# A change to a kernel

A Trainium2 kernel in raw Bass. Each change is traced through the code before it is run; then its result is given, and at the end why.

## The inputs

From the reference program:

~~~python
D_MODEL = 1024
BATCH = 1
SEQ = 1024
DEPTH = 1
N_MIXERS = 2
N_LAYERS_A = (DEPTH + N_MIXERS - 1) // N_MIXERS
N_LAYERS_B = DEPTH // N_MIXERS
N_META = 16
D_RNN = D_MODEL
N_LRU_BLOCKS = 4
LRU_BLOCK = D_RNN // N_LRU_BLOCKS
CONV_WIDTH = 4
LRU_C = 8.0
HEAD_DIM = 64
N_Q_HEADS = D_MODEL // HEAD_DIM
N_KV_HEADS = 4
Q_PER_KV = N_Q_HEADS // N_KV_HEADS
WINDOW = 128
QKV_WIDTH = (N_Q_HEADS + 2 * N_KV_HEADS) * HEAD_DIM
N_BUCKETS = 32
MAX_EXACT = N_BUCKETS // 2
MAX_DISTANCE = WINDOW
N_EXPERTS = 64
TOP_K = 8
N_GROUPS = 8
TOPK_GROUPS = 4
D_EXPERT = 256
D_SHARED = 256
ROUTED_SCALE = 2.5
EXPERT_BLOCK = 256
ALPHA = (2 * DEPTH) ** 0.25
BETA = (8 * DEPTH) ** -0.25
LN_EPS = 1e-5
kernel_name = "hybrid_rglru_swa_sink_moe_deepnorm"
_drawn_inputs = setup_inputs
def setup_inputs(seed: int = 0) -> dict:
    key = jax.random.key(seed)
    ks = jax.random.split(key, 24)
    f32 = jnp.float32
    nrm = lambda k, s, sc: jax.random.normal(k, s, f32) * sc
    u = jax.random.uniform(ks[8], (N_LAYERS_A, D_RNN), f32, minval=0.9, maxval=0.999)
    s8 = u ** (1.0 / LRU_C)
    a_param = jnp.log(s8) - jnp.log1p(-s8)
    return {
        "x": nrm(ks[0], (BATCH, SEQ, D_MODEL), 1.0),
        "meta_tokens": nrm(ks[1], (N_META, D_MODEL), 1.0),
        "rg_w_in": nrm(ks[2], (N_LAYERS_A, D_MODEL, 2 * D_RNN), D_MODEL ** -0.5),
        "rg_b_in": nrm(ks[3], (N_LAYERS_A, 2 * D_RNN), 0.01),
        "rg_conv_w": nrm(ks[4], (N_LAYERS_A, CONV_WIDTH, D_RNN), CONV_WIDTH ** -0.5),
        "rg_conv_b": nrm(ks[5], (N_LAYERS_A, D_RNN), 0.01),
        "rg_w_gates": nrm(ks[6], (N_LAYERS_A, N_LRU_BLOCKS, LRU_BLOCK, 2 * LRU_BLOCK), LRU_BLOCK ** -0.5),
        "rg_b_gates": nrm(ks[7], (N_LAYERS_A, N_LRU_BLOCKS, 2 * LRU_BLOCK), 0.01),
        "rg_a_param": a_param,
        "rg_w_out": nrm(ks[9], (N_LAYERS_A, D_RNN, D_MODEL), D_RNN ** -0.5 * BETA),
        "attn_w_qkv": nrm(ks[10], (N_LAYERS_B, D_MODEL, QKV_WIDTH), D_MODEL ** -0.5),
        "attn_sinks": nrm(ks[11], (N_LAYERS_B, N_Q_HEADS), 1.0),
        "attn_w_o": nrm(ks[12], (N_LAYERS_B, N_Q_HEADS * HEAD_DIM, D_MODEL), (N_Q_HEADS * HEAD_DIM) ** -0.5 * BETA),
        "rel_bias_table": nrm(ks[13], (N_BUCKETS, N_Q_HEADS), 0.5),
        "ln_gain": 1.0 + nrm(ks[14], (DEPTH, 2, D_MODEL), 0.02),
        "ln_bias": nrm(ks[15], (DEPTH, 2, D_MODEL), 0.02),
        "router_w": nrm(ks[16], (DEPTH, D_MODEL, N_EXPERTS), D_MODEL ** -0.5),
        "router_bias": nrm(ks[17], (DEPTH, N_EXPERTS), 0.01),
        "expert_w_gu": nrm(ks[18], (DEPTH, N_EXPERTS, D_MODEL, 2 * D_EXPERT), D_MODEL ** -0.5),
        "expert_w_down": nrm(ks[19], (DEPTH, N_EXPERTS, D_EXPERT, D_MODEL), D_EXPERT ** -0.5 * BETA),
        "shared_w_gu": nrm(ks[20], (DEPTH, D_MODEL, 2 * D_SHARED), D_MODEL ** -0.5),
        "shared_w_down": nrm(ks[21], (DEPTH, D_SHARED, D_MODEL), D_SHARED ** -0.5 * BETA),
    }
def setup_inputs(seed=0):
    import zlib
    import numpy as np
    out = dict(_drawn_inputs(seed))
    spreads = {}
    factors = {'rg_b_gates': 16.76}
    for name, (base, spread) in spreads.items():
        noise = np.random.default_rng([zlib.crc32(name.encode()), seed]).standard_normal(out[name].shape)
        drawn = base * np.exp(spread * noise) if base else spread * noise
        out[name] = __import__('jax').numpy.asarray(drawn.astype(out[name].dtype))
    for name, factor in factors.items():
        out[name] = (out[name] * factor).astype(out[name].dtype)
    return out
~~~

## The kernel

This version passes the check below. Parts that the changes do not touch are left out, as marked.

~~~python
import concourse.bass as bass
import numpy as np
from concourse import mybir
from concourse.alu_op_type import AluOpType as ALU
ACT = mybir.ActivationFunctionType
AX = mybir.AxisListType.X
F32 = mybir.dt.float32
F32R = mybir.dt.float32r
BF16 = mybir.dt.bfloat16
I32 = mybir.dt.int32
U32 = mybir.dt.uint32
P = 128
D = 1024
KT = D // P
N_META = 16
SEQ = 1024
L = N_META + SEQ
CHUNK = 348
LP = 3 * CHUNK
TILES = -(-L // P)
ROWS = [min(P, L - i * P) for i in range(TILES)]
LRU_BLOCKS = 4
LB = D // LRU_BLOCKS
LT = LB // P
CONV = 4
LRU_C = 8.0
EARLY = KT - LT
AHEAD = 2
E = 64
TOP_K = 8
GROUPS = 8
GSIZE = E // GROUPS
TOP_GROUPS = 4
F = 256
FT = F // P
ROUTED_SCALE = 2.5
ALPHA = 2.0 ** 0.25
LN_EPS = 1e-5
BIG = 3e38
SQ = 32
NQ = P // SQ
QD = D // NQ
REST = (36, 0)
BLOCK = tuple(P + r for r in REST)
GB = tuple(-(-n // SQ) for n in BLOCK)
LO = 64
assert max(REST) <= LO
# ... lines 48 to 54 stand in the diff
assert GB[0] + (MORE_MAX - 1) * NQ <= SLOTS
HALF = E // 2
# ... lines 57 to 63 left out
DOWNS = tuple(4 if r else 2 for r in REST)
# ... lines 65 to 67 left out
C_BIN, C_CW, C_CB, C_BG, C_AP = 0, 16, 48, 56, 72
# ... lines 69 to 73 left out
    def at(self, name, offset, shape, dtype):
        return self.nc.alloc_sbuf_tensor_at(name, list(shape), dtype, offset=self.base + offset)
class Chain:
    def __init__(self, eng, sem):
        self.eng, self.sem, self.n = eng, sem, 0
    def step(self, ins):
        self.n += 1
        ins.then_inc(self.sem, 1)
        self.eng.wait_ge(self.sem, self.n)
# ... lines 83 to 86 left out
def build(nc, hT, h_rows, w_in, chan, w_gates, w_out, ln, router_w, router_b, w_gu, w_down,
          sh_gu, sh_down, out):
    m = SbufMap(nc)
    sem = lambda name: nc.alloc_semaphore(name)
    bank = nc.alloc_psum_tensor("bank", [P, 8, 512], F32)
    h1_rows = nc.dram_tensor("h1_rows", (L, D), F32).ap()
    h1_quarters = h1_rows.rearrange("t (q f) -> (t q) f", q=NQ)
    expert_list = nc.dram_tensor("expert_list", (LIST, 2), F32).ap()
    routed_rows = nc.dram_tensor("routed_rows", (ALL_ROWS, D), F32).ap()
    sched_dram = nc.dram_tensor("sched_dram", (P, 4), I32).ap()
# ... lines 97 to 101 left out
    iota_e = m.at("iota_e", o + 1280, [P, E], F32)
# ... lines 103 to 105 left out
    rank_f = m.at("rank_f", o + 1824, [P, 2, TOP_K], F32)
    pick = m.at("pick", o + 1600, [P, 2, 6], F32)
    block_id = m.at("block_id", o + 2112, [P, 1], F32)
    block_id_i = m.at("block_id_i", o + 2144, [P, 1], I32)
# ... lines 110 to 116 stand in the diff
    par = m.at("par", o + 5056, [P, C_N], F32)
    lru_coef = m.at("lru_coef", o + 5376, [P, 2, KT], F32)
    sp_tmp = m.at("sp_tmp", o + 5440, [P, 4, KT], F32)
    stats = m.at("stats", o + 5568, [P, 2, 6], F32)
    mv = m.at("mv", o + 5632, [P, 2], F32)
    rstd = m.at("rstd", o + 5664, [P, 2], F32)
    mask = m.at("mask", o + 5696, [P, E], BF16)
# ... lines 124 to 128 left out
    from_row = [m.at(f"from_row{j}", o + 5312 + 32 * j, [P, 6], I32) for j in range(2)]
# ... lines 130 to 156 left out
    h_in = m.at("h_in", 83200, [P, D], F32)
    hot = m.at("hot", 87296, [P, TOP_K, E], F32)
    picked = m.at("picked", 89344, [P, TOP_K, E], F32)
    ln_b = m.at("ln_b", 91392, [P, 2, D], F32)
    rw = m.at("rw", 209600, [P, KT, E], F32)
    scores = m.at("scores", o + 1024, [P, E], F32)
    choice = m.at("choice", 66432, [P, E], F32)
    top_of = m.at("top_of", 66176, [P, GROUPS, 8], F32)
    small = m.at("small", 211648, [P, 10, 8], F32)
    idx_u = m.at("idx_u", 211968, [P, 2, 8], U32)
    ghot = m.at("ghot", 212032, [P, TOP_GROUPS, GROUPS], F32)
    expert = m.at("expert", 212160, [P, TOP_K], F32)
    h1T = m.at("h1T", 132992, [P, KT, LP], F32)
    h1 = m.at("h1", 166432, [P, TILES, D], F32)
# ... lines 171 to 178 left out
    lists = m.at("lists", 66816, [P, LINE, 2], F32)
# ... lines 180 to 189 left out
    sched_i = m.at("sched_i", 127776, [P, 6], I32)
    ranked = m.at("ranked", 127808, [P, 5, E], F32)
    ranked_i = m.at("ranked_i", 127808, [P, 5, E], I32)
# ... lines 193 to 216 left out
    dve_step = sem("dve_step")
# ... lines 218 to 222 left out
    z_hi_ready, z_lo_ready = sem("z_hi_ready"), sem("z_lo_ready")
    dve_steps, pool_n = [], [0]
    cols = lambda i: slice(i * P, i * P + ROWS[i])
# ... lines 226 to 248 left out
    with nc.Block() as block:
# ... lines 250 to 289 left out
        def _(pool):
# ... lines 291 to 307 left out
            s.step(pool.iota(block_id_i[:, :], pattern=[[1, 1]], base=0, channel_multiplier=1))
# ... lines 309 to 314 stand in the diff
            pool.memset(blank[:, :], 0.0).then_inc(blank_ready, 1)
# ... lines 316 to 461 left out
        def _(dve):
            s = Chain(dve, dve_step)
            dve.wait_ge(pool_step, 1)
            for k in range(KT):
                dve.wait_ge(hT_hi_ready, k + 1)
                dve.tensor_tensor(hT_lo[:, k, :], hT_raw[:, k, :], hT_hi[:, k, :].bitcast(F32),
                                  ALU.subtract).then_inc(hT_lo_ready, 1)
            dve.wait_ge(places_ready, 1)
            dve.tensor_scalar(lane_i[:, :], block_id_i[:, :], 2, 3, ALU.logical_shift_right,
# ... lines 471 to 482 stand in the diff
            v = sp_tmp[:, 3, :]
# ... lines 484 to 539 left out
            dve_steps.append(s.n)
# ... lines 541 to 548 stand in the diff
    h1_stored = sem("h1_stored")
    place_ready, listed = sem("place_ready"), sem("listed")
    pool_steps = pool_n[0]
    sh_loaded = sem("sh_loaded")
# ... lines 553 to 558 stand in the diff
    from_ready, of_step, of_ready = sem("from_ready"), sem("of_step"), sem("of_ready")
# ... lines 560 to 567 left out
    def loads(i, j):
# ... lines 569 to 575 stand in the diff
    y_rest_ready = sem("y_rest_ready")
    sp_pass, pool_pass, pe_pass = sem("sp_pass"), sem("pool_pass"), sem("pe_pass")
    dve_pass = sem("dve_pass")
    def blocks_to_run(eng):
# ... lines 580 to 585 stand in the diff
            for b in range(2):
# ... lines 587 to 589 left out
    with nc.Block() as block:
        @block.sync
        def _(sp):
            for i, r in enumerate(ROWS):
                if i == TILES - 1:
                    sp.wait_ge(z_lo_ready, AHEAD + TILES)
# ... lines 596 to 600 left out
                if i == 0:
                    sp.dma_start(ln_b[:, :, :], ln[0:2, :].unsqueeze(0).to_broadcast([P, 2, D])
                                 ).then_inc(b_loaded, 16)
                    sp.dma_start(rw[:, :, :], router_w.rearrange("(k p) e -> p k e", p=P)
                                 ).then_inc(b_loaded, 16)
                    sp.dma_start(rbias[:, :], router_b.to_broadcast([P, E])).then_inc(b_loaded, 16)
                if i >= 1:
                    sp.wait_ge(norm_ready, i)
                    sp.dma_start(h1_rows[cols(i - 1), :], h1[0:ROWS[i - 1], i - 1, :]
                                 ).then_inc(h1_stored, 16)
# ... lines 611 to 623 stand in the diff
                             w_gu[bass.ds(e, 1), :, f].rearrange("o p k c -> p (o k) c")
                             ).then_inc(wgu_loaded[j % 2][f], 16)
            def load_wd(i, j):
                e = of_block(sp, i + j, 1, E - 1)
# ... lines 628 to 642 stand in the diff
                         ).then_inc(sdn_loaded, 16)
            sp.dma_start(ln_f[:, :, :], ln[2:4, :].unsqueeze(0).to_broadcast([P, 2, D])
                         ).then_inc(lnf_loaded, 16)
# ... lines 646 to 651 stand in the diff
# ... lines 652 to 658 left out
        def _(pool):
            s = Chain(pool, pool_step)
            s.n = pool_steps
            pool.memset(h1T[:, :, L:LP], 0.0).then_inc(z_clear, 1)
            pool.wait_ge(list_cleared, 16)
            def enlist(i):
                r = ROWS[i]
                pool.wait_ge(place_ready, i + 1)
                for j in range(TOP_K):
                    pool.indirect_dma_start(
# ... lines 669 to 690 stand in the diff
# ... lines 691 to 693 left out
                for g in range(GB[b]):
                    pool.indirect_dma_start(
# ... lines 696 to 702 stand in the diff
            fetch(0, 0)
            fetch(0, 1)
# ... lines 705 to 710 stand in the diff
# ... lines 711 to 719 left out
                for half, r in enumerate((P, REST[b])[0:STORES[b]]):
                    pool.indirect_dma_start(
# ... lines 722 to 724 left out
                        in_=ysb[b][0:r, half, :], in_offset=None, compute_op=ALU.add
# ... lines 726 to 741 stand in the diff
                if i == 0:
                    pe.wait_ge(consts_ready, 1)
                if i:
                    pe.wait_ge(h1T_moved, i)
                for k in range(KT):
                    mm = pe.transpose(bank[:, 4 + k // 4, (k % 4) * P:(k % 4) * P + r],
                                      h1[0:r, i, k * P:(k + 1) * P], ident[0:r, 0:r])
                mm.then_inc(turned, 1)
            def logits(i):
                r = ROWS[i]
                pe.wait_ge(h1T_moved, i + 1)
                if i == 0:
                    pe.wait_ge(b_loaded, 48)
                if i >= 2:
                    pe.wait_ge(rank_read, i - 1)
                for k in range(KT):
                    mm = pe.matmul(bank[0:r, 6 + i % 2, 0:E], h1T[:, k, cols(i)], rw[:, k, :],
                                   start=(k == 0), stop=(k == KT - 1))
                mm.then_inc(logits_ready, 1)
            def rank(i):
                r = ROWS[i]
                pe.wait_ge(mask_ready, i + 1)
                pe.matmul(bank[0:r, 6 + i % 2, E:2 * E], ones[:, 0:r], cum[:, i % 2, :],
                          start=True, stop=False)
                pe.matmul(bank[0:r, 6 + i % 2, E:2 * E], tri[0:r, 0:r], mask[0:r, :],
                          start=False, stop=True).then_inc(rank_ready, 1)
            def shared_up(f, half, c):
                if f and c == 0:
                    pe.wait_ge((sh_act, sh_ready)[half], f)
                for k in range(KT):
                    mm = pe.matmul(bank[:, 3 * half + c, 0:CHUNK],
                                   sgu[:, k, half * F + f * P:half * F + (f + 1) * P],
                                   h1T[:, k, c * CHUNK:(c + 1) * CHUNK],
# ... lines 775 to 814 stand in the diff
                pe.sem_inc(pe_pass, 1)
                for f in range(FT):
                    pe.wait_ge(wgu_loaded[b][f], loads(i, j))
                    pe.sem_inc(pe_pass, 1)
                    pe.wait_ge(hid_ready, (i + j) * FT + f + 1)
                    for half in range(2):
                        c = half * P
                        for k in range(KT):
                            mm = pe.matmul(bank[:, 2 * f + half, 0:BLOCK[b]],
# ... lines 824 to 826 left out
            def down(i, j):
                t, b = i + j, j % 2
                for k in range(FT):
# ... lines 830 to 834 left out
                    for c in range(2):
# ... lines 836 to 841 left out
                        if last:
                            mm.then_inc(down_done, 1)
                    for c in range(2 if REST[b] else 0):
# ... lines 845 to 848 left out
                        mm = pe.matmul(bank[:, 6 + c, :], hid_hi[b][:, k, P:2 * P], w[c][1],
                                       start=False, stop=last)
# ... lines 851 to 856 stand in the diff
                down(i, j)
        @block.scalar
        def _(act):
            def split_z(i):
                r = ROWS[i]
                if i >= 2:
                    act.wait_ge(mix_ready, i - 1)
# ... lines 864 to 905 stand in the diff
                for k in range(FT):
# ... lines 907 to 923 left out
        def _(dve):
            s = Chain(dve, dve_step)
            s.n = dve_steps[-1]
            def split_z(i):
                r = ROWS[i]
                k = slice(EARLY if i < AHEAD else 0, KT)
                dve.wait_ge(z_hi_ready, AHEAD + i + 1)
                dve.tensor_tensor(z_lo[i % 2][:, k, 0:r], zT[:, k, cols(i)],
                                  z_hi[i % 2][:, k, 0:r].bitcast(F32), ALU.subtract
                                  ).then_inc(z_lo_ready, 1)
            def norm_begin(i):
                r = ROWS[i]
                dve.wait_ge(mix_ready, i + 1)
                dve.wait_ge(h_loaded, 16 * (i + 1))
# ... lines 938 to 961 stand in the diff
                for g in range(GROUPS):
                    ins = dve.max(top_of[0:r, g, :], choice[0:r, g * GSIZE:(g + 1) * GSIZE])
# ... lines 964 to 992 stand in the diff
                s.step(dve.reciprocal(sm(8)[:, 2:3], sm(8)[:, 1:2]))
# ... lines 994 to 1002 stand in the diff
                dve.tensor_tensor(
                    picked[0:r, :, :], hot[0:r, :, :],
                    bank[0:r, 6 + i % 2, E:2 * E].unsqueeze(1).to_broadcast([r, TOP_K, E]),
                    ALU.mult).then_inc(rank_read, 1)
                dve.wait_ge(rank_read, i + 1)
                if i + 1 < TILES:
                    s.step(dve.tensor_tensor(cum[:, (i + 1) % 2, :], cum[:, i % 2, :],
                                             mask[:, :], ALU.add))
                s.step(dve.tensor_reduce(small[0:r, 9, :], picked[0:r, :, :], AX, ALU.add))
                low, high = rank_i[0:r, 0, :], rank_i[0:r, 1, :]
                s.step(dve.tensor_scalar(rank_f[0:r, 0, :], small[0:r, 9, :], BLOCK[0] - 0.5,
                                         float(SKIP), ALU.is_gt, ALU.mult))
# ... lines 1015 to 1049 stand in the diff
                                     ALU.subtract).then_inc(sched_ready, 1)
            dve.wait_ge(sched_ready, 1)
            for g in range(0, E, 8):
                s.step(dve.max(srt[:, g:g + 8], key))
                if g + 8 < E:
                    s.step(dve.match_replace(key, srt[:, g:g + 8], key, -BIG))
# ... lines 1056 to 1096 stand in the diff
                                    (y_act, 1), (y_dve, YS[1]), (ysb_free, 1), (hid_ready, FT)):
                dve.sem_inc(done_sem, count)
# ... lines 1099 to 1114 stand in the diff
                dve.wait_ge(of_step, t * 2 + 1)
# ... lines 1116 to 1119 left out
            def turn(i, j):
                b = j % 2
                dve.wait_ge(gathered[b], loads(i, j) * GB[b])
                dve.transpose(xT[b][:, :, :].rearrange("p k (g a) -> p k g a", a=SQ),
                              xg[b][:, :, :].rearrange("p g (k c) -> p k g c", c=SQ)
                              ).then_inc(xT_ready, 1)
            def hidden(i, j, f):
# ... lines 1127 to 1135 left out
                dve.wait_ge(hid_step, t * 2 * FT + 2 * f + 2)
                low = dve.tensor_tensor(hid_lo[b][:, f, :], hid[:, f, 0:P],
                                        hid_hi[b][:, f, 0:P].bitcast(F32), ALU.subtract)
                if REST[b]:
                    low = dve.tensor_tensor(hid_hi[b][:, f, P + LO:P + LO + REST[b]],
# ... lines 1141 to 1152 stand in the diff
            turn(0, 0)
# ... lines 1154 to 1161 stand in the diff
                    dve.wait_ge(wd_hi_ready, t * FT + k + 1)
# ... lines 1163 to 1191 left out
    sh_down_done, sh_read, summed = sem("sh_down_done"), sem("sh_read"), sem("summed")
# ... lines 1193 to 1311 left out
~~~

## The check

Each version is built for the chip and then run in the instruction-level simulator with its race detector on. The run must end, and the outputs must be finite and agree with the reference within bounds. A version can fail by a data race, a semaphore race, a deadlock, NaN or inf, wrong values, a read of memory that it has not written, or a refusal by the build. The simulator fills memory that was never written with NaN and refuses most reads of bytes that still belong to an earlier tile.

## Change 1, to the kernel above

~~~diff
--- before.py
+++ after.py
@@ -48,7 +48,9 @@
 SLOTS = 36
 SKIP = GB[0] * SQ - BLOCK[0]
 MORE_MAX = -(-(L + SKIP - P) // P)
-LINE = (E + 1) * SLOTS
+COLS = E + 1
+LINE = COLS * SLOTS
+FIRST = GB[0] * COLS
 LIST = SQ * LINE
 LIST_COLS = LIST // P
 assert LIST % P == 0 and P == 4 * SQ and GB[1] == NQ
@@ -110,7 +112,9 @@
     lane_i = m.at("lane_i", o + 2464, [P, 1], I32)
     lane = m.at("lane", o + 2496, [P, 1], F32)
     of_pair = m.at("of_pair", o + 2528, [P, 4], F32)
-    pair = lambda k: of_pair[:, k:k + 1]
+    extra, eps = of_pair[:, 0:1], of_pair[:, 1:2]
+    nmean = m.at("nmean", o + 2240, [P, 2], F32)
+    sum_sq = m.at("sum_sq", o + 2272, [P, 1], F32)
     place = m.at("place", o + 2176, [P, TILES, TOP_K], I32)
     rbias = m.at("rbias", o + 2752, [P, E], F32)
     sched_row = m.at("sched_row", o + 3008, [1, 4 * P], I32)
@@ -309,6 +313,7 @@
             s.step(pool.tensor_copy(iota_e[:, :], iota_e_i[:, :]))
             s.step(pool.tensor_copy(block_id[:, :], block_id_i[:, :]))
             s.step(pool.memset(cum[:, 0, :], 0.0))
+            s.step(pool.memset(eps, LN_EPS))
             pool.iota(pads_i[:, :], pattern=[[1, LIST_COLS]], base=0,
                       channel_multiplier=LIST_COLS).then_inc(places_ready, 1)
             pool.memset(pads[:, :, 1], 0.0).then_inc(pads_ready, 1)
@@ -471,12 +476,7 @@
                               ALU.logical_shift_left)
             s.step(dve.tensor_scalar(pads_i[:, :], pads_i[:, :], 7, None, ALU.bitwise_and))
             s.step(dve.tensor_copy(lane[:, :], lane_i[:, :]))
-            s.step(dve.tensor_scalar(pair(0), block_id[:, :], -float(HALF), None, ALU.add))
-            s.step(dve.tensor_scalar(pair(1), block_id[:, :], HALF - 0.5, None, ALU.is_gt))
-            s.step(dve.tensor_scalar(pair(2), block_id[:, :], HALF - 0.5, None, ALU.is_lt))
-            s.step(dve.tensor_scalar(pair(3), pair(1), float(E * SLOTS), None, ALU.mult))
-            s.step(dve.scalar_tensor_tensor(pair(2), block_id[:, :], float(HALF), pair(2),
-                                            ALU.add, ALU.mult))
+            s.step(dve.tensor_scalar(extra, block_id[:, :], -float(HALF), None, ALU.add))
             dve.tensor_scalar(pads[:, :, 0], pads_i[:, :], lane[:, 0:1], float(L), ALU.add,
                               ALU.add).then_inc(pads_ready, 1)
             a, e, r, q2 = par[:, C_AP:C_AP + KT], sp_tmp[:, 0, :], sp_tmp[:, 1, :], sp_tmp[:, 2, :]
@@ -541,8 +541,9 @@
     b_loaded = sem("b_loaded")
     h_loaded, h_used = sem("h_loaded"), sem("h_used")
     z_clear = sem("z_clear")
-    mix_ready, var_ready, std_ready = sem("mix_ready"), sem("var_ready"), sem("std_ready")
-    centred, norm_ready = sem("centred"), sem("norm_ready")
+    mix_ready, mean_ready, std_ready = sem("mix_ready"), sem("mean_ready"), sem("std_ready")
+    sum_ready, norm_ready = sem("sum_ready"), sem("norm_ready")
+    scores_read = sem("scores_read")
     turned, h1T_moved = sem("turned"), sem("h1T_moved")
     logits_ready, scores_ready = sem("logits_ready"), sem("scores_ready")
     mask_ready, rank_ready, rank_read = sem("mask_ready"), sem("rank_ready"), sem("rank_read")
@@ -553,6 +554,7 @@
     count_ready = sem("count_ready")
     sched_ready, sched_stored, sched_loaded = (sem("sched_ready"), sem("sched_stored"),
                                                sem("sched_loaded"))
+    first_ready = sem("first_ready")
     sh_up, sh_act, sh_ready = sem("sh_up"), sem("sh_act"), sem("sh_ready")
     hid_clear = sem("hid_clear")
     up_done, down_done = sem("up_done"), sem("down_done")
@@ -569,7 +571,7 @@
         return i * 8 + j // 2 * 16 + 16
     wgu_loaded = [[sem(f"wgu_loaded{j}_{f}") for f in range(FT)] for j in range(2)]
     wd_loaded = [sem(f"wd_loaded{j}") for j in range(2)]
-    lists_loaded = sem("lists_loaded")
+    lists_loaded, lists_rest_loaded = sem("lists_loaded"), sem("lists_rest_loaded")
     gathered = [sem(f"gathered{j}") for j in range(2)]
     wd_hi_ready, wd_lo_ready = sem("wd_hi_ready"), sem("wd_lo_ready")
     lnf_loaded, sdn_loaded = sem("lnf_loaded"), sem("sdn_loaded")
@@ -580,6 +582,9 @@
         return eng.value_load(sched_i[0:1, 4:5], min_val=E, max_val=T_MAX)
     def of_block(eng, t, what, top):
         return eng.value_load(sched_row[0:1, bass.ds(t * 2 + what, 1)], min_val=0, max_val=top)
+    def groups_of(eng, t, b):
+        at = of_block(eng, t, 0, (SLOTS - GB[b]) * COLS + E)
+        return lists[:, bass.ds(at, GB[b], COLS), :]
     def steps(eng):
         n = eng.value_load(sched_i[0:1, 5:6], min_val=E - 4, max_val=T_MAX - 4)
         with eng.Fori(0, n, 2) as i:
@@ -611,13 +616,7 @@
             i = TILES - 1
             sp.wait_ge(norm_ready, TILES)
             sp.dma_start(h1_rows[cols(i), :], h1[0:ROWS[i], i, :]).then_inc(h1_stored, 16)
-            sp.wait_ge(sched_ready, 3)
-            sp.dma_start(sched_dram, sched_i[:, 0:4]).then_inc(sched_stored, 16)
-            sp.wait_ge(sched_stored, 16)
-            sp.dma_start(sched_row[:, :], sched_dram.rearrange("(o b) c -> o (b c)", o=1)
-                         ).then_inc(sched_loaded, 16)
-            sp.wait_ge(sched_loaded, 16)
-            sp.wait_ge(listed, 16 * TILES * TOP_K)
+            sp.wait_ge(first_ready, 1)
             def load_wgu(i, j, f):
                 e = of_block(sp, i + j, 1, E - 1)
                 sp.dma_start(wgu[j % 2][:, f, :, :],
@@ -628,15 +627,16 @@
                 sp.dma_start(wd_raw[j % 2][:, :, :],
                              w_down[bass.ds(e, 1)].rearrange("o p k c -> p (o k) c")
                              ).then_inc(wd_loaded[j % 2], 16)
-            for q in range(NQ):
-                sp.dma_start(lists[q * SQ:(q + 1) * SQ, :, :],
-                             expert_list.rearrange("(a c) w -> a c w", a=SQ)
-                             ).then_inc(lists_loaded, 16)
             load_wgu(0, 0, 0)
             load_wgu(0, 0, 1)
             load_wd(0, 0)
             load_wgu(0, 1, 0)
             load_wgu(0, 1, 1)
+            sp.wait_ge(listed, 16 * TILES * TOP_K)
+            for q in range(NQ):
+                sp.dma_start(lists[q * SQ:(q + 1) * SQ, FIRST:, :],
+                             expert_list.rearrange("(a c) w -> a c w", a=SQ)[:, FIRST:, :]
+                             ).then_inc(lists_rest_loaded, 16)
             sp.wait_ge(sh_up, 2 * FT)
             load_wd(0, 1)
             sp.dma_start(sdn[:, :, :], sh_down.rearrange("(k p) c -> p k c", p=P)
@@ -646,6 +646,7 @@
             for f in range(FT):
                 sp.wait_ge(up_done, UPS + 2 * f + 2)
                 load_wgu(0, 2, f)
+            sp.wait_ge(sched_loaded, 16)
             for i, j, more in steps(sp):
                 for f in range(FT if more >= 3 else 0):
                     sp.wait_ge(up_done, (i + j) * UPS + 2 * UPS + 2 * f + 2)
@@ -669,22 +670,15 @@
                         out=expert_list,
                         out_offset=bass.IndirectOffsetOnAxis(ap=place[0:r, i, j:j + 1], axis=0),
                         in_=entry[0:r, i, j, :], in_offset=None).then_inc(listed, 16)
-            for i, r in enumerate(ROWS):
-                pool.wait_ge(centred, i + 1)
-                if i == 0:
-                    pool.wait_ge(b_loaded, 48)
-                s.step(pool.tensor_tensor(h1[0:r, i, :], h1[0:r, i, :], ln_b[0:r, 0, :], ALU.mult))
-                pool.tensor_tensor(h1[0:r, i, :], h1[0:r, i, :], ln_b[0:r, 1, :], ALU.add
-                                   ).then_inc(norm_ready, 1)
-                if i >= 3:
-                    enlist(i - 3)
+            for i in range(TILES - 2):
+                enlist(i)
             pool.wait_ge(z_lo_ready, AHEAD + TILES)
             pool.wait_ge(norm_ready, TILES)
             for b in range(2):
                 pool.memset(hid_hi[b][:, :, :].bitcast(F32), 0.0).then_inc(hid_clear, 1)
                 pool.memset(hid_lo[b][:, :, :].bitcast(F32), 0.0).then_inc(hid_clear, 1)
                 pool.memset(xg[b][:, :, :], 0.0).then_inc(xg_clear, 1)
-            for i in range(TILES - 3, TILES):
+            for i in range(TILES - 2, TILES):
                 enlist(i)
             pool_n[0] = s.n
             def fetch(i, j):
@@ -696,7 +690,6 @@
                         out=xg[b][:, g, :], out_offset=None, in_=h1_quarters,
                         in_offset=bass.IndirectOffsetOnAxis(ap=from_row[b][:, g:g + 1], axis=0),
                         bounds_check=NQ * L - 1, oob_is_err=False).then_inc(gathered[b], 16)
-            pool.wait_ge(sched_loaded, 16)
             pool.wait_ge(routed_cleared, 16)
             pool.wait_ge(h1_stored, 16 * TILES)
             pool.wait_ge(xg_clear, 2)
@@ -705,6 +698,7 @@
             for j in range(2, 4):
                 pool.wait_ge(xT_ready, j - 1)
                 fetch(0, j)
+            pool.wait_ge(sched_loaded, 16)
             for i, j, more in steps(pool):
                 t, b = i + j, j % 2
                 if more >= 4:
@@ -726,16 +720,18 @@
                         ).then_inc(y_stored[b], 16)
         @block.tensor
         def _(pe):
-            def mix(i):
-                if i >= 2:
-                    pe.wait_ge(h_used, i - 1)
-                pe.wait_ge(z_hi_ready, AHEAD + i + 1)
-                pe.wait_ge(z_lo_ready, AHEAD + i + 1)
-                for k in range(EARLY if i < AHEAD else 0, KT):
+            def mix(i, ks):
+                if ks[0] in (0, EARLY):
+                    if i >= 2:
+                        pe.wait_ge(h_used, i - 1)
+                    pe.wait_ge(z_hi_ready, AHEAD + i + 1)
+                    pe.wait_ge(z_lo_ready, AHEAD + i + 1)
+                for k in ks:
                     if i == 0:
                         wait_wout(pe, k)
                     mm = mix_product(pe, i, k)
-                mm.then_inc(mix_ready, 1)
+                if ks[-1] == KT - 1:
+                    mm.then_inc(mix_ready, 1)
             def turn(i):
                 r = ROWS[i]
                 pe.wait_ge(norm_ready, i + 1)
@@ -775,40 +771,43 @@
                                    start=(k == 0), stop=(k == KT - 1))
                 if c == 2:
                     mm.then_inc(sh_up, 1)
-            for i in range(TILES + 3):
-                if i < TILES:
-                    mix(i)
-                if i == TILES:
-                    pe.wait_ge(sh_loaded, 16)
-                    pe.wait_ge(h_used, TILES)
-                    for c in range(2):
-                        shared_up(0, 0, c)
-                if i == 2:
-                    turn(0)
-                if 2 <= i <= TILES:
-                    turn(i - 1)
-                if 0 <= i - 2 < TILES:
-                    logits(i - 2)
-                if i == TILES + 1:
-                    pe.wait_ge(h1T_moved, TILES)
-                    for half, c in ((0, 2), (1, 0), (1, 1)):
-                        shared_up(0, half, c)
-                if i == TILES + 2:
-                    shared_up(0, 1, 2)
-                    shared_up(1, 0, 0)
-                if 0 <= i - 3:
-                    rank(i - 3)
+            for i in range(AHEAD):
+                mix(i, range(EARLY, KT))
+            mix(2, range(2))
+            turn(0)
+            mix(2, range(2, EARLY))
+            turn(1)
+            mix(2, range(EARLY, KT))
+            logits(0)
+            logits(1)
+            rank(0)
+            for i in range(3, TILES):
+                mix(i, range(5))
+                turn(i - 1)
+                mix(i, range(5, KT))
+                logits(i - 1)
+                rank(i - 2)
+            pe.wait_ge(sh_loaded, 16)
+            pe.wait_ge(h_used, TILES)
+            shared_up(0, 0, 0)
+            turn(TILES - 1)
+            shared_up(0, 0, 1)
+            logits(TILES - 1)
+            rank(TILES - 2)
+            pe.wait_ge(h1T_moved, TILES)
+            shared_up(0, 0, 2)
+            shared_up(0, 1, 0)
+            rank(TILES - 1)
             r, t = ROWS[-1], TILES - 1
-            pe.wait_ge(rank_read, TILES)
             pe.matmul(bank[:, 7, 0:E], ones[:, :], cum[:, t % 2, :], start=True, stop=False)
             pe.matmul(bank[:, 7, 0:E], ones[0:r, :], mask[0:r, :], start=False, stop=True
                       ).then_inc(count_ready, 1)
-            for half, c in ((0, 1), (0, 2), (1, 0), (1, 1), (1, 2)):
-                shared_up(1, half, c)
+            for f, half, c in ((0, 1, 1), (0, 1, 2), (1, 0, 0), (1, 0, 1), (1, 0, 2),
+                               (1, 1, 0), (1, 1, 1), (1, 1, 2)):
+                shared_up(f, half, c)
             pe.wait_ge(sh_act, FT)
             pe.wait_ge(sh_ready, FT)
             pe.wait_ge(sched_ready, 1)
-            pe.wait_ge(sched_loaded, 16)
             def up(i, j):
                 b = j % 2
                 pe.wait_ge(xT_ready, i + j + 1)
@@ -851,6 +850,7 @@
                         if last:
                             mm.then_inc(down_done, 1)
             up(0, 0)
+            pe.wait_ge(sched_loaded, 16)
             for i, j, more in steps(pe):
                 if more:
                     up(i, j + 1)
@@ -864,42 +864,72 @@
                 k = slice(EARLY if i < AHEAD else 0, KT)
                 act.activation(z_hi[i % 2][:, k, 0:r], zT[:, k, cols(i)], ACT.Copy
                                ).then_inc(z_hi_ready, 1)
+            def deviation(i):
+                r = ROWS[i]
+                junk = h1[0:r, i + 1, :] if i + 1 < TILES else h_in[0:r, :]
+                act.wait_ge(mean_ready, i + 1)
+                act.activation(junk, h1[0:r, i, :], ACT.Square, bias=nmean[0:r, 1:2],
+                               accum_out=sum_sq[0:r, :]).then_inc(sum_ready, 1)
+                act.wait_ge(sum_ready, i + 1)
+                act.activation(rstd[0:r, 0:1], sum_sq[0:r, :], ACT.Sqrt, scale=1.0 / D,
+                               bias=eps[0:r, :]).then_inc(std_ready, 1)
+            def move_turned(t):
+                r = ROWS[t]
+                act.wait_ge(turned, t + 1)
+                if t == 0:
+                    act.wait_ge(z_clear, 1)
+                act.activation(h1T[:, :, cols(t)],
+                               bank[:, 4:6, :].rearrange("p b (k t) -> p (b k) t", t=P)[:, :, 0:r],
+                               ACT.Copy).then_inc(h1T_moved, 1)
+            def score(t):
+                r = ROWS[t]
+                act.wait_ge(logits_ready, t + 1)
+                if t:
+                    act.wait_ge(scores_read, t)
+                act.activation(scores[0:r, :], bank[0:r, 6 + t % 2, 0:E], ACT.Sigmoid
+                               ).then_inc(scores_ready, 1)
             split_z(0)
             split_z(1)
-            for i in range(TILES + 2):
+            deviation(0)
+            split_z(2)
+            deviation(1)
+            split_z(3)
+            move_turned(0)
+            move_turned(1)
+            score(0)
+            for i in range(2, TILES):
+                deviation(i)
                 if i + 2 < TILES:
                     split_z(i + 2)
-                if i < TILES:
-                    r = ROWS[i]
-                    act.wait_ge(var_ready, i + 1)
-                    act.activation(rstd[0:r, 0:1], rstd[0:r, 0:1], ACT.Sqrt).then_inc(std_ready, 1)
-                if 0 <= i - 1 < TILES:
-                    t, r = i - 1, ROWS[i - 1]
-                    act.wait_ge(turned, t + 1)
-                    if t == 0:
-                        act.wait_ge(z_clear, 1)
-                    act.activation(h1T[:, :, cols(t)],
-                                   bank[:, 4:6, :].rearrange("p b (k t) -> p (b k) t", t=P)[:, :, 0:r],
-                                   ACT.Copy).then_inc(h1T_moved, 1)
-                if 0 <= i - 2:
-                    t, r = i - 2, ROWS[i - 2]
-                    act.wait_ge(logits_ready, t + 1)
-                    if t:
-                        act.wait_ge(mask_ready, t)
-                    act.activation(scores[0:r, :], bank[0:r, 6 + t % 2, 0:E], ACT.Sigmoid
-                                   ).then_inc(scores_ready, 1)
-            for f in range(FT):
+                if i == 2:
+                    score(1)
+                move_turned(i)
+                score(i)
+            def gate(f):
                 act.wait_ge(sh_up, 2 * f + 1)
                 act.activation(rows3(sg[:, f, :]), bank[:, 0:3, 0:CHUNK], ACT.Silu
                                ).then_inc(sh_act, 1)
+            gate(0)
+            act.wait_ge(listed, 16 * TILES * TOP_K)
+            for q in range(NQ):
+                act.dma_start(lists[q * SQ:(q + 1) * SQ, 0:FIRST, :],
+                              expert_list.rearrange("(a c) w -> a c w", a=SQ)[:, 0:FIRST, :]
+                              ).then_inc(lists_loaded, 16)
+            act.wait_ge(sched_ready, 3)
+            act.dma_start(sched_dram[HALF:, :], sched_i[HALF:, 0:4]).then_inc(sched_stored, 16)
+            act.wait_ge(sched_stored, 16)
+            act.dma_start(sched_row[:, 4 * HALF:],
+                          sched_dram[HALF:, :].rearrange("(o b) c -> o (b c)", o=1)
+                          ).then_inc(sched_loaded, 16)
+            gate(1)
             def silu(i, j, f):
                 act.wait_ge(up_done, (i + j) * UPS + UPS + 2 * f + 1)
                 act.activation(gact[:, f, 0:BLOCK[j % 2]], bank[:, 2 * f, 0:BLOCK[j % 2]], ACT.Silu
                                ).then_inc(silu_ready, 1)
             act.wait_ge(h1_stored, 16 * TILES)
-            act.wait_ge(sched_loaded, 16)
             silu(0, 0, 0)
             silu(0, 0, 1)
+            act.wait_ge(sched_loaded, 16)
             for i, j, more in steps(act):
                 t, b = i + j, j % 2
                 act.wait_ge(wd_loaded[b], loads(i, j))
@@ -938,24 +968,23 @@
                 dve.scalar_tensor_tensor(
                     h1[0:r, i, :].rearrange("p (b n) -> p b n", b=2),
                     h_in[0:r, :].rearrange("p (b n) -> p b n", b=2), ALPHA,
-                    bank[0:r, 2 * (i % 2):2 * (i % 2) + 2, :], ALU.mult, ALU.add
-                    ).then_inc(h_used, 1)
+                    bank[0:r, 2 * (i % 2):2 * (i % 2) + 2, :], ALU.mult, ALU.add,
+                    accum_out=nmean[0:r, 0:1]).then_inc(h_used, 1)
                 dve.wait_ge(h_used, i + 1)
-                s.step(dve.bn_stats(stats[0:r, 0, :], h1[0:r, i, 0:512]))
-                s.step(dve.bn_stats(stats[0:r, 1, :], h1[0:r, i, 512:D]))
-                s.step(dve.bn_aggr(mv[0:r, :], stats[0:r, :, :]))
-                dve.tensor_scalar(rstd[0:r, 0:1], mv[0:r, 1:2], LN_EPS, None, ALU.add
-                                  ).then_inc(var_ready, 1)
+                dve.tensor_scalar(nmean[0:r, 1:2], nmean[0:r, 0:1], -1.0 / D, None, ALU.mult
+                                  ).then_inc(mean_ready, 1)
             def norm_end(i):
-                r = ROWS[i]
+                r, x = ROWS[i], h1[0:ROWS[i], i, :]
+                if i == 0:
+                    dve.wait_ge(b_loaded, 48)
                 dve.wait_ge(std_ready, i + 1)
-                s.step(dve.reciprocal(rstd[0:r, 1:2], rstd[0:r, 0:1]))
-                dve.tensor_scalar(h1[0:r, i, :], h1[0:r, i, :], mv[0:r, 0:1], rstd[0:r, 1:2],
-                                  ALU.subtract, ALU.mult).then_inc(centred, 1)
+                dve.reciprocal(rstd[0:r, 1:2], rstd[0:r, 0:1])
+                s.step(dve.scalar_tensor_tensor(x, x, nmean[0:r, 1:2], ln_b[0:r, 0, :],
+                                                ALU.add, ALU.mult))
+                dve.scalar_tensor_tensor(x, x, rstd[0:r, 1:2], ln_b[0:r, 1, :],
+                                         ALU.mult, ALU.add).then_inc(norm_ready, 1)
             def route(i):
                 r = ROWS[i]
-                if i == 0:
-                    dve.wait_ge(b_loaded, 48)
                 sm = lambda j: small[0:r, j, :]
                 dve.wait_ge(scores_ready, i + 1)
                 s.step(dve.tensor_tensor(choice[0:r, :], scores[0:r, :], rbias[0:r, :], ALU.add))
@@ -964,29 +993,27 @@
                 s.step(ins)
                 s.step(dve.tensor_tensor(sm(0), top_of[0:r, :, 0], top_of[0:r, :, 1], ALU.add))
                 s.step(dve.max(sm(1), sm(0)))
-                s.step(dve.max_index(idx_u[0:r, 0, :], sm(1), sm(0)))
-                s.step(dve.tensor_copy(sm(2), idx_u[0:r, 0, :]))
-                s.step(dve.tensor_tensor(
-                    ghot[0:r, :, :],
-                    iota_e[0:r, 0:GROUPS].unsqueeze(1).to_broadcast([r, TOP_GROUPS, GROUPS]),
-                    sm(2)[:, 0:TOP_GROUPS].unsqueeze(2).to_broadcast([r, TOP_GROUPS, GROUPS]),
-                    ALU.is_equal))
-                s.step(dve.tensor_reduce(sm(3), ghot[0:r, :, :].rearrange("p j g -> p g j"), AX,
+                s.step(dve.memset(sm(1)[:, TOP_GROUPS:], -BIG))
+                s.step(dve.match_replace(sm(2), sm(1), sm(0), BIG))
+                s.step(dve.tensor_scalar(sm(4), sm(2), BIG / 2, -BIG, ALU.is_lt, ALU.mult))
+                by_group = choice[0:r, :].rearrange("p (g m) -> p g m", g=GROUPS)
+                s.step(dve.tensor_tensor(by_group, by_group,
+                                         sm(4).unsqueeze(2).to_broadcast([r, GROUPS, GSIZE]),
                                          ALU.add))
-                s.step(dve.tensor_scalar(sm(4), sm(3), -1.0, BIG, ALU.add, ALU.mult))
-                by_group = choice[0:r, :].rearrange("p (g m) -> p g m", g=GROUPS)
-                wide = lambda v: v.unsqueeze(2).to_broadcast([r, GROUPS, GSIZE])
-                s.step(dve.tensor_tensor(by_group, by_group, wide(sm(3)), ALU.mult))
-                s.step(dve.tensor_tensor(by_group, by_group, wide(sm(4)), ALU.add))
                 s.step(dve.max(sm(5), choice[0:r, :]))
                 s.step(dve.max_index(idx_u[0:r, 1, :], sm(5), choice[0:r, :]))
+                s.step(dve.match_replace(choice[0:r, :], sm(5), choice[0:r, :], BIG))
+                dve.tensor_scalar(mask[0:r, :], choice[0:r, :], BIG / 2, None, ALU.is_gt
+                                  ).then_inc(mask_ready, 1)
                 s.step(dve.tensor_copy(expert[0:r, :], idx_u[0:r, 1, :]))
                 s.step(dve.tensor_tensor(
                     hot[0:r, :, :], iota_e[0:r, :].unsqueeze(1).to_broadcast([r, TOP_K, E]),
                     expert[0:r, :].unsqueeze(2).to_broadcast([r, TOP_K, E]), ALU.is_equal))
-                s.step(dve.tensor_tensor(
+                dve.tensor_tensor(
                     picked[0:r, :, :], hot[0:r, :, :],
-                    scores[0:r, :].unsqueeze(1).to_broadcast([r, TOP_K, E]), ALU.mult))
+                    scores[0:r, :].unsqueeze(1).to_broadcast([r, TOP_K, E]), ALU.mult
+                    ).then_inc(scores_read, 1)
+                dve.wait_ge(scores_read, i + 1)
                 s.step(dve.tensor_reduce(sm(7), picked[0:r, :, :], AX, ALU.add))
                 s.step(dve.tensor_reduce(sm(8)[:, 0:1], sm(7), AX, ALU.add))
                 s.step(dve.tensor_scalar(sm(8)[:, 1:2], sm(8)[:, 0:1], 1e-20, None, ALU.add))
@@ -994,9 +1021,6 @@
                 s.step(dve.tensor_scalar(entry[0:r, i, :, 1].bitcast(F32), sm(7),
                                          sm(8)[:, 2:3], ROUTED_SCALE,
                                          ALU.mult, ALU.mult))
-                with nc.allow_low_precision(reason="at most one 1 is summed"):
-                    dve.tensor_reduce(mask[0:r, :], hot[0:r, :, :].rearrange("p j e -> p e j"),
-                                      AX, ALU.add).then_inc(mask_ready, 1)
             def places(i):
                 r = ROWS[i]
                 dve.wait_ge(rank_ready, i + 1)
@@ -1015,35 +1039,42 @@
                 s.step(dve.tensor_tensor(low, small[0:r, 9, :], rank_f[0:r, 0, :], ALU.add))
                 s.step(dve.tensor_scalar(high, low, 5, None, ALU.logical_shift_right))
                 s.step(dve.tensor_scalar(low, low, SQ - 1, None, ALU.bitwise_and))
-                s.step(dve.scalar_tensor_tensor(rank_f[0:r, 0, :], low, float(LINE), high,
-                                                ALU.mult, ALU.add))
-                dve.scalar_tensor_tensor(place[0:r, i, :], expert[0:r, :], float(SLOTS),
+                s.step(dve.scalar_tensor_tensor(rank_f[0:r, 0, :], low, float(LINE),
+                                                expert[0:r, :], ALU.mult, ALU.add))
+                dve.scalar_tensor_tensor(place[0:r, i, :], high, float(COLS),
                                          rank_f[0:r, 0, :], ALU.mult, ALU.add
                                          ).then_inc(place_ready, 1)
             dve.wait_ge(consts_ready, 1)
             split_z(0)
             split_z(1)
-            for i in range(TILES + 3):
+            for i in range(2):
+                norm_begin(i)
+                norm_end(i)
+                split_z(i + 2)
+            for i in range(2, TILES):
+                norm_begin(i)
+                if i == 2:
+                    route(0)
+                else:
+                    places(i - 2)
+                norm_end(i)
                 if i + 2 < TILES:
                     split_z(i + 2)
-                if i < TILES:
-                    norm_begin(i)
-                if 0 <= i - 3:
-                    places(i - 3)
-                if i < TILES:
-                    norm_end(i)
-                if 0 <= i - 2 < TILES:
-                    route(i - 2)
+                if i == 2:
+                    places(0)
+                route(i - 1)
+            places(TILES - 2)
+            route(TILES - 1)
+            places(TILES - 1)
             dve_steps.append(s.n)
             def gate_shared(f):
                 dve.wait_ge(sh_act, f + 1)
                 dve.wait_ge(sh_up, 2 * f + 2)
                 dve.tensor_tensor(rows3(sh[:, f, :]), rows3(sg[:, f, :]), bank[:, 3:6, 0:CHUNK],
                                   ALU.mult).then_inc(sh_ready, 1)
-            gate_shared(0)
             key, srt, expert_of, tokens, more, ends = (cnt[:, j, :] for j in range(6))
             code, low, one, done, part = (ranked[:, j, :] for j in range(5))
-            code_i, low_i = ranked_i[:, 0, :], ranked_i[:, 1, :]
+            code_i, low_i, more_i = ranked_i[:, 0, :], ranked_i[:, 1, :], ranked_i[:, 3, :]
             sc = lambda j: sched[:, j:j + 1]
             dve.wait_ge(count_ready, 1)
             dve.scalar_tensor_tensor(key, bank[:, 7, 0:E], float(E), iota_e[:, :], ALU.mult,
@@ -1056,41 +1087,38 @@
             s.step(dve.tensor_scalar(code_i, srt, float(E - 1), None, ALU.add))
             s.step(dve.tensor_scalar(low_i, code_i, E - 1, None, ALU.bitwise_and))
             s.step(dve.tensor_scalar(expert_of, low_i, -1.0, float(E - 1), ALU.mult, ALU.add))
+            dve.tensor_copy(sched_row[:, 0:4 * HALF].rearrange("o (p b w) -> o b p w", b=2, w=2),
+                            expert_of[0:1, :].rearrange("o (b p) -> o b p", b=2).unsqueeze(3
+                                ).to_broadcast([1, 2, HALF, 2])).then_inc(first_ready, 1)
             s.step(dve.tensor_scalar(low_i, code_i, 6, None, ALU.logical_shift_right))
             s.step(dve.tensor_scalar(part, low_i, BLOCK[0] + 0.5, float(SKIP), ALU.is_gt, ALU.mult))
-            dve.scalar_tensor_tensor(tokens[:, 0:HALF], low_i[:, 0:HALF],
-                                     float(P - GB[0] * SQ), part[:, 0:HALF], ALU.add, ALU.add)
-            s.step(dve.tensor_tensor(tokens[:, HALF:E], low_i[:, HALF:E], part[:, HALF:E],
-                                     ALU.add))
+            s.step(dve.scalar_tensor_tensor(more_i[:, 0:HALF], low_i[:, 0:HALF],
+                                            float(2 * P - 1 - GB[0] * SQ), part[:, 0:HALF],
+                                            ALU.add, ALU.add))
+            s.step(dve.scalar_tensor_tensor(more_i[:, HALF:E], low_i[:, HALF:E], float(P - 1),
+                                            part[:, HALF:E], ALU.add, ALU.add))
             s.step(dve.memset(one, 1.0))
-            s.step(dve.tensor_scalar(more, tokens, float(P), None, ALU.is_gt))
-            for k in range(2, MORE_MAX + 1):
-                s.step(dve.scalar_tensor_tensor(more, tokens, float(k * P), more, ALU.is_gt,
-                                                ALU.add))
+            s.step(dve.tensor_scalar(more_i, more_i, 7, None, ALU.logical_shift_right))
+            s.step(dve.tensor_scalar(more, more_i, -1.0, 0.0, ALU.add, ALU.max))
             s.step(dve.tensor_tensor_scan(ends, one, more, 0.0, ALU.mult, ALU.add))
+            gate_shared(0)
             s.step(dve.tensor_scalar(sched_i[:, 4:5], ends[:, E - 1:E], 2.0, float(E), ALU.mult,
                                      ALU.add))
             s.step(dve.tensor_scalar(sched_i[:, 5:6], sched_i[:, 4:5], 4, None, ALU.subtract))
-            s.step(dve.tensor_scalar(low[:, 0:HALF], iota_e[:, 0:HALF], block_id[:, 0:1], None,
-                                     ALU.is_equal))
-            s.step(dve.tensor_tensor(low[:, 0:HALF], low[:, 0:HALF], expert_of[:, 0:HALF],
-                                     ALU.mult))
-            s.step(dve.tensor_reduce(sc(1), low[:, 0:HALF], AX, ALU.add))
-            s.step(dve.scalar_tensor_tensor(sc(0), sc(1), float(SLOTS), pair(3), ALU.mult, ALU.add))
-            s.step(dve.tensor_scalar(done, ends, pair(0), None, ALU.is_le))
+            s.step(dve.tensor_scalar(done, ends, extra, None, ALU.is_le))
             s.step(dve.tensor_reduce(sc(4), done, AX, ALU.add))
             s.step(dve.tensor_tensor(part, more, done, ALU.mult))
             s.step(dve.tensor_reduce(sc(5), part, AX, ALU.add))
-            s.step(dve.tensor_scalar(sc(5), pair(0), sc(5), float(NQ), ALU.subtract, ALU.mult))
+            s.step(dve.tensor_scalar(sc(5), extra, sc(5), float(NQ), ALU.subtract, ALU.mult))
             s.step(dve.tensor_scalar(sc(6), sc(4), HALF - 0.5, float(GB[0] - NQ), ALU.is_lt,
                                      ALU.mult))
             s.step(dve.tensor_scalar(sc(6), sc(6), sc(5), float(NQ), ALU.add, ALU.add))
-            s.step(dve.tensor_tensor(sc(6), sc(6), pair(1), ALU.mult))
-            s.step(dve.tensor_tensor(sc(4), sc(4), pair(2), ALU.add))
             s.step(dve.tensor_scalar(done, iota_e[:, :], sc(4), None, ALU.is_equal))
             s.step(dve.tensor_tensor(part, done, expert_of, ALU.mult))
             s.step(dve.tensor_reduce(sc(3), part, AX, ALU.add))
-            s.step(dve.scalar_tensor_tensor(sc(2), sc(3), float(SLOTS), sc(6), ALU.mult, ALU.add))
+            s.step(dve.scalar_tensor_tensor(sc(2), sc(6), float(COLS), sc(3), ALU.mult, ALU.add))
+            s.step(dve.memset(sc(0), float(E)))
+            s.step(dve.memset(sc(1), 0.0))
             s.step(dve.tensor_copy(sched_i[:, 0:4], sched[:, 0:4]))
             dve.sem_inc(sched_ready, 2)
             for done_sem, count in ((up_done, UPS), (down_done, DOWNS[1]),
@@ -1099,16 +1127,14 @@
             dve_steps.append(s.n)
             def rows_from(i, j):
                 b = j % 2
-                g = of_block(dve, i + j, 0, LINE - SLOTS)
-                dve.tensor_scalar(from_row[b][:, 0:GB[b]], lists[:, bass.ds(g, GB[b]), 0],
+                dve.tensor_scalar(from_row[b][:, 0:GB[b]], groups_of(dve, i + j, b)[:, :, 0],
                                   float(NQ), quarter[:, 0:1], ALU.mult, ALU.add
                                   ).then_inc(from_ready, 1)
             def rows_of(i, j):
                 t, b = i + j, j % 2
-                g = of_block(dve, t, 0, LINE - SLOTS)
                 dve.tensor_tensor(
                     picks[:, :, :, 0:GB[b]],
-                    lists[:, bass.ds(g, GB[b]), :].rearrange("p g w -> p w g").unsqueeze(1
+                    groups_of(dve, t, b).rearrange("p g w -> p w g").unsqueeze(1
                         ).to_broadcast([P, 2, 2, GB[b]]),
                     pick[:, :, 0:GB[b]].unsqueeze(2).to_broadcast([P, 2, 2, GB[b]]), ALU.mult
                     ).then_inc(of_step, 1)
@@ -1141,12 +1167,10 @@
                                             hid[:, f, P:n], hid_hi[b][:, f, P:n].bitcast(F32),
                                             ALU.subtract)
                 low.then_inc(hid_ready, 1)
-            for f in range(1, FT):
-                gate_shared(f)
             dve.wait_ge(h1_stored, 16 * TILES)
-            dve.wait_ge(sched_loaded, 16)
             dve.wait_ge(hid_clear, 4)
             dve.wait_ge(lists_loaded, 16 * NQ)
+            dve.wait_ge(first_ready, 1)
             rows_from(0, 0)
             rows_from(0, 1)
             rows_of(0, 0)
@@ -1154,8 +1178,11 @@
             rows_from(0, 2)
             turn(0, 1)
             rows_from(0, 3)
+            gate_shared(1)
             hidden(0, 0, 0)
             hidden(0, 0, 1)
+            dve.wait_ge(lists_rest_loaded, 16 * NQ)
+            dve.wait_ge(sched_loaded, 16)
             for i, j, more in steps(dve):
                 t, b = i + j, j % 2
                 for k in range(FT):
~~~

### Trace

1. The hunks, in order.
 - Constants: `COLS = E + 1` = 65, `LINE` = 65 * 36 = 2340 (unchanged in value), `FIRST = GB[0] * COLS`. GB[0] = ceil(164/32) = 6, so FIRST = 390.
 - Buffers: `pair` goes; `extra`, `eps` are columns 0 and 1 of `of_pair`; new `nmean` at o+2240 and `sum_sq` at o+2272.
 - Pool prologue: `memset(eps, LN_EPS)`. DVE prologue: five `pair` steps become one for `extra`.
 - Semaphores: `mean_ready`, `sum_ready`, `scores_read`, `first_ready`, `lists_rest_loaded` replace or join `var_ready`, `centred`.
 - `groups_of` reads `lists` with a stride of 65.
 - SP: early weight loads wait `first_ready`; the schedule transfer moves to ACT; `lists` loads in two parts.
 - Pool: the normalization arithmetic is gone, `enlist` runs over tiles 0 to 6, then 7 and 8.
 - PE: `mix` is split by k, and the order of turn, logits, rank and shared_up is rewritten.
 - ACT: `deviation`, `move_turned`, `score`, and the DMAs.
 - DVE: norm, route, places and the schedule are rewritten.

2. The list layout. Place is now `low * LINE + high * COLS + expert`, with `high` the group. The group stride in `groups_of` is COLS, and the base for slot 0 is the expert number, below 65. The second base is `sc(6) * COLS + sc(3)`; idle blocks take column E = 64. The largest start is (36 - GB[b]) * 65 + 64, and the last element read is then 35 * 65 + 64 = 2339, inside LINE = 2340. This is consistent.

3. Split of `lists`. The first 390 columns hold groups 0 to 5 of every expert. Blocks 0 and 2 read 6 groups from `e`, the last at 5 * 65 + e, at most 389. Blocks 1 and 3 have GB[1] = 4 groups. `first_ready` fills words 0 to 127 of `sched_row`, 32 pairs of two words each for b = 0 and 1. Blocks 2p and 2p+1 get `expert_of[p]` and `expert_of[32+p]`, both as list base and as expert. The rest, words 128 on, comes through the ACT DMA at `4 * HALF`. The two writes touch separate bytes, so this closes.

4. New operands for the engines. `match_replace(sm(2), sm(1), sm(0), BIG)` has the argument order of the existing `match_replace(key, srt, key, -BIG)`. The last four entries of `sm(1)` are set to -BIG, which matches no group sum, so four groups are marked. `is_lt BIG/2` times -BIG penalises the others. Then `choice` is masked and the eight maxima are marked. `mask` is BF16 and holds 0 or 1. No refusal is visible in these lines.

5. Addresses of the new tensors. `nmean = m.at("nmean", o + 2240, [P, 2], F32)` covers o+2240 to o+2248 in each partition. `sum_sq` covers o+2272 to o+2276. The next line is `place = m.at("place", o + 2176, [P, TILES, TOP_K], I32)`. L = 1040, so TILES = 9, and `place` takes 9 * 8 * 4 = 288 bytes: o+2176 to o+2464, which is exactly where `lane_i` starts. Tile i of `place` starts at o+2176+32i. Tile 2 is o+2240 to o+2272 and tile 3 is o+2272 to o+2304. So `nmean` lies on `place[:, 2, 0:2]` and `sum_sq` on `place[:, 3, 0]`. The question is whether their lives are disjoint; sharing bytes is legal in itself through `at`, which allocates at a fixed offset.

6. Lives, in DVE order. `norm_begin(i)` writes `nmean` for i = 0 to 8. `places(t)` writes `place[0:r, t, :]`. In the loop, i = 4 runs `norm_begin(4)`, then `places(2)`, then `norm_end(4)`. So `places(2)` writes o+2240 to o+2272 between the write of `nmean` for tile 4 and its use: `scalar_tensor_tensor(x, x, nmean[0:r, 1:2], ...)` in `norm_end(4)`. The negative mean is replaced by the int32 place of the second choice, whose bits as float32 are a tiny number. The mean of tile 4 is therefore not subtracted.

7. Ordering against ACT at the same point. `deviation(4)` waits `mean_ready` 5 and reads `bias=nmean[0:r, 1:2]`. `places(2)` on DVE waits for `rank_ready` 3 and then for DVE's own steps. PE issues `rank(2)` in its trip i = 4, after `logits(3)`, which needs `h1T_moved` 4. ACT's `move_turned(3)` and `score(3)` stand before `deviation(4)` in ACT's stream, so nothing in that chain includes the completion of `deviation(4)`. DVE's waits on `std_ready` 5 and `sum_ready` come only in or after `norm_end(4)`, later than `places(2)`. The write of `place[:, 2, 1]` and the read of `nmean` by ACT are unordered.

8. Ordering against the Pool DMA. After `place_ready` reaches 3, `enlist(2)` issues eight indirect DMAs whose offsets are `place[0:r, 2, j:j+1]`. DVE goes on: `norm_begin(5)` writes `nmean[0:r, 0:1]` by `accum_out` and `nmean[0:r, 1:2]`, the offsets for j = 0 and 1. Its waits are `mix_ready`, `h_loaded` and `h_used`; no wait on `listed` stands there. So the list offsets can be overwritten while the DMA reads them, and nothing orders the two. Later `norm_begin` calls, up to tile 8, write there again.

9. `sum_sq` at tile 3. ACT writes it in every `deviation`. `places(3)` runs on DVE at i = 5, between `norm_begin(5)` and `norm_end(5)`, and writes `place[:, 3, 0]`; ACT's `deviation(5)` may be writing or reading the same word. `deviation(6)` then writes it while `enlist(3)` can still be reading it. This is a second unordered pair of the same kind.

10. The remaining places. `eps` is set by Pool before `places_ready`, which DVE waits for early, and ACT reads it only after DVE's `mean_ready`. The unwaited `dve.reciprocal` is followed by a waited instruction before its result is used; the Trainium skill's VectorE page says that one intervening DVE op removes the stale read. `scores` are rewritten only after `scores_read` t, incremented by their last reader. `junk = h1[0:r, i + 1, :]` is written by ACT before `std_ready`, which `norm_end(i)` awaits ahead of `norm_begin(i + 1)`. These close.

11. PSUM in the new PE order. The count matmul into bank 7 no longer waits for `rank_read` 9. For tile 8 the rank lies in bank 6 (8 % 2 = 0), and bank 7 last held tile 7. `logits(8)` waits for `rank_read` 7, so it does not cover tile 7; `rank(8)` waits for `mask_ready` 9, produced by `route(8)` after `places(7)` in DVE order. `places(7)` waits for its `rank_read` 8. That orders bank 7.

12. Weighing. The layout, schedule and PSUM changes hold up on these lines. The overlap of `nmean` and `sum_sq` with `place` does not: unordered accesses by ACT against DVE, and by DVE against the Pool DMAs, appear from tile 2 of `place` onward. The clobbered mean of tile 4 is also certain. The race detector meets the unordered pair first, around trip i = 4, so a data race is the forecast.

Verdict before the run: it fails with a data race (chance of passing: 3 in 100).

### Result

The version failed with a data race.

~~~text
RaceCondition: Single-core race (core 0)
WRITE(place_66) without proper synchronization with prior op READ(nmean_64) which is Activation instruction #119, but this WRITE is only synchronized with Activation instructions through #117.
Prior Instruction I-4653 : ACT Activation wait:S[mean_ready]>=5 out=[dt.float32@h1_132_set+5120:[[9216, 128], [1, 1024]], dt.float32@sum_sq_65_set:[[1, 128], [1, 1]]] in=[dt.float32@h1_132_set+4096:[[9216, 128], [1, 1024]], dt.float32@nmean_64_set+1:[[2, 128], [1, 1]], 1, 0] func=ActivationFunctionType.Square  update:S[sum_ready]++1
Current Instruction I-5147 : DVE TensorScalarPtr wait:S[dve_step]>=171 out=[dt.int32@place_66_set+16:[[72, 128], [1, 8]]] in=[dt.int32@rank_i_56_set+8:[[16, 128], [1, 8]], 65, dt.float32@rank_f_57_set:[[16, 128], [1, 8]]] op0=AluOpType.mult reverse0=False op1=AluOpType.add reverse1=False apply_transpose=False is_tensor_scalar_addr=False is_scalar_tensor_tensor=True is_tensor_tensor_scan=False negate_second_output=False  update:S[place_ready]++1
~~~

## Trying a fix

Steps 5 to 7 already found this fault. The message's READ is `deviation(4)` taking `nmean_64_set+1` after `mean_ready` 5; its WRITE is `places(2)` storing `place_66_set+16`, tile 2's eight words, after `dve_step` 171. DVE is ordered only through Activation instruction #117, short of #119.

~~~diff
--- before.py
+++ after.py
@@ -114,6 +114,5 @@
     of_pair = m.at("of_pair", o + 2528, [P, 4], F32)
     extra, eps = of_pair[:, 0:1], of_pair[:, 1:2]
-    nmean = m.at("nmean", o + 2240, [P, 2], F32)
-    sum_sq = m.at("sum_sq", o + 2272, [P, 1], F32)
+    nmean = of_pair[:, 2:4]
     place = m.at("place", o + 2176, [P, TILES, TOP_K], I32)
     rbias = m.at("rbias", o + 2752, [P, E], F32)
@@ -124,4 +123,5 @@
     stats = m.at("stats", o + 5568, [P, 2, 6], F32)
     mv = m.at("mv", o + 5632, [P, 2], F32)
+    sum_sq = mv[:, 0:1]
     rstd = m.at("rstd", o + 5664, [P, 2], F32)
     mask = m.at("mask", o + 5696, [P, E], BF16)
~~~

Columns 2 and 3 of `of_pair` lost their users with `pair`, and `mv` lost its user in `norm_begin`, so both `nmean` and `sum_sq` leave `place`. DVE awaits `std_ready` before rewriting `nmean`, and ACT awaits `mean_ready` before rewriting `sum_sq`. No space is added. The remaining risk is a hidden race in the earlier weight loads or the split list loads, whose other buffers are partly left out. A pass is more likely than not. Chance of passing: 76 in 100.

The patched version passed the check.

The run confirms that taking `nmean` and `sum_sq` off `place` ends the reported race; the patched version was not run on a chip. The patch cures the fault, adds no wait and gives up neither an overlap nor a part of the change. Neither hunk was tested alone. The printed lines do not show every use of `mv` and `of_pair`; that no left-out line needs the reused columns during these lives rests on the pass. `nmean` on `mv`, with `sum_sq` in column 2 of `of_pair`, would also do by the printed lines. The risk that the forecast saw in the earlier loads did not show.

## Why change 1 failed

The message gives the rule: a write must be synchronized with an earlier read of the same bytes. Before the change, the mean was kept in `mv`, apart from `place`, and the variance sum had no buffer of its own.

A chip would be harmed (not run): by DVE's own order `places(2)` replaces the mean before `norm_end(4)` uses it, whatever ACT does. DVE could also overwrite offsets while `enlist(2)` reads them; that hazard left with the same move.

The trace in hindsight. Step 5 decided it, by the bytes of `place`, and steps 6 and 7 gave the order behind the reported pair.

Step 7 is false in one phrase, "DVE's waits on `std_ready` 5 and `sum_ready`": the printed wait on `sum_ready` is ACT's, inside `deviation`; `norm_end` waits on `std_ready`. The finding does not depend on it.

The pairs of steps 8 and 9 were not reported, since the run stopped at the first; in the patched version both overlaps are gone, through the moves of `nmean` and `sum_sq`. The pass also bears out, for the simulator, the list layout, the `lists` split and the bank 7 order of steps 2, 3 and 11.

To carry over. When a change adds a tensor at a fixed offset, work out its byte range from shape and dtype, and that of every tensor that may reach its bytes, wherever it is declared. Where two overlap, check that each write to one is ordered with the other's reads and writes, and that it does not replace a value still to be read.
